# A change to a kernel

A Trainium2 kernel in Tile. Each change is traced through the code before it is run; then its result is given, and at the end why.

## The inputs

From the reference program:

~~~python
D_MODEL = 2048
BATCH = 1
SEQ = 256
DEPTH = 1
MEM_LEN = 256
HEAD_DIM = 128
MOBA_HEADS = 8
MOBA_BLOCK = 256
MOBA_TOPK = 3
MOBA_Q_CHUNK = 16
DIL_CONFIGS = ((128, 1), (512, 4), (2048, 16))
DIL_HEADS_PER_GROUP = 4
MEM_HEADS = 4
MEM_HEAD_DIM = 256
ROPE_THETA = 10000.0
RMS_EPS = 1e-6
NEG = -1e30
N_BRANCH = 3
W_A = MOBA_HEADS * HEAD_DIM
W_B_QKV = len(DIL_CONFIGS) * DIL_HEADS_PER_GROUP * HEAD_DIM
W_B_OUT = DIL_HEADS_PER_GROUP * HEAD_DIM
W_M = MEM_HEADS * MEM_HEAD_DIM
IN_SPLITS = (W_A, W_A, W_A, W_A, W_B_QKV, W_B_QKV, W_B_QKV, W_B_OUT, W_M, W_M, N_BRANCH * D_MODEL)
IN_WIDTH = sum(IN_SPLITS)
D_MIX = D_MODEL
D_LRU = D_MIX // 2
D_RET = D_MIX - D_LRU
LRU_BLOCKS = 8
LRU_BLOCK_W = D_LRU // LRU_BLOCKS
CONV_W = 4
LRU_C = 8.0
RET_HEADS = 8
RET_HD = D_RET // RET_HEADS
CHUNK = 128
ROPE_BASE = 10000.0
D_FF = ((8 * D_MODEL + 3 * 256 - 1) // (3 * 256)) * 256
EPS = 1e-6
D_IN = 2 * D_LRU + 4 * D_RET
_drawn_inputs = setup_inputs
def setup_inputs(seed=0):
    out = dict(first_inputs(seed))
    for name, value in second_inputs(seed + 1).items():
        if name != "x":
            out[name + "_2"] = value
    return out
def setup_inputs(seed=0):
    import zlib
    import numpy as np
    out = dict(_drawn_inputs(seed))
    spreads = {}
    factors = {'norm_in_g': 4.155,
     'norm_mem_g': 8.0,
     'ln1_w_2': 2.993,
     'conv_b_2': 9.186,
     'gate_a_b_2': 64.0,
     'gate_x_b_2': 64.0,
     'ret_gn_w_2': 6.805,
     'ln2_w_2': 3.998,
     'final_norm_w_2': 7.622}
    for name, (base, spread) in spreads.items():
        noise = np.random.default_rng([zlib.crc32(name.encode()), seed]).standard_normal(out[name].shape)
        drawn = base * np.exp(spread * noise) if base else spread * noise
        out[name] = __import__('jax').numpy.asarray(drawn.astype(out[name].dtype))
    for name, factor in factors.items():
        out[name] = (out[name] * factor).astype(out[name].dtype)
    return out
~~~

## The kernel

This version passes the check below.

~~~python
from collections import deque
from contextlib import ExitStack
import numpy as np
import concourse.bass as bass
import concourse.tile as tile
from concourse import mybir
from concourse._compat import with_exitstack
F32 = mybir.dt.float32
F32R = mybir.dt.float32r
AF = mybir.ActivationFunctionType
ALU = mybir.AluOpType
AX = mybir.AxisListType
P = 128
S = 256
D = 2048
NT = 2
KD = D // P
NCH = 4
EPS = 1e-6
DFF = 5632
NSLOT = 26
RBUFS = 4
TBUFS = 2
PATTERN = "SDSD"
PC = {}
_o = 0
for _n, _w in (("gmem", 16), ("gin", 16), ("gfin", 16), ("ln1", 16), ("ln2", 16), ("convw", 32),
               ("convb", 8), ("ba", 8), ("bx", 8), ("lam", 8), ("gn", 8)):
    PC[_n] = (_o, _w)
    _o += _w
NPAR = _o
CC = {}
_o = 0
for _n, _w in (("ident", 128), ("mask", 768), ("cos", 128), ("sin", 128)):
    CC[_n] = (_o, _w)
    _o += _w
NCONST = _o
@with_exitstack
def two_blocks(ctx: ExitStack, tc: tile.TileContext, x, xT, mem, memT, w_in, w_mem_kv, w_proj_a,
               w_proj_b, w_proj_m, w_out, w_in2, gaw, gxw, w_out2, w_gate, w_up, w_down,
               params, gfin_row, wfin_row, consts, decay, out):
    nc = tc.nc
    cp = ctx.enter_context(tc.tile_pool(name="cp", bufs=1))
    wp = ctx.enter_context(tc.tile_pool(name="wp", bufs=4))
    sp = ctx.enter_context(tc.tile_pool(name="sp", bufs=NSLOT))
    tp = ctx.enter_context(tc.tile_pool(name="tp", bufs=2))
    pp = ctx.enter_context(tc.tile_pool(name="pp", bufs=8, space=bass.MemoryType.PSUM))
    V = nc.vector
    A = nc.scalar
    def slot(shape, name, dt=F32):
        return sp.tile(shape, dt, tag="s4", name=name)
    def w512(name, shape=(P, 512)):
        return tp.tile(list(shape), F32, tag="w512", name=name, bufs=5)
    def small(shape, name, bufs=2):
        return tp.tile(shape, F32, tag=name, name=name, bufs=bufs)
    def f32(ap):
        return ap.bitcast(F32)
    def bank(name, shape=(P, 512)):
        return pp.tile(list(shape), F32, tag="ps", name=name)
    urgent = deque()
    queue = deque()
    done = set()
    def later(key, *pieces, q=queue):
        for i, p in enumerate(pieces):
            q.append((key if i == len(pieces) - 1 else None, p))
    def soon(key, *pieces):
        later(key, *pieces, q=urgent)
    def pause():
        pass
    def issue():
        key, piece = (urgent or queue).popleft()
        piece()
        if key is not None:
            done.add(key)
    def need(key):
        while key not in done:
            issue()
    par = cp.tile([P, NPAR], F32, name="par")
    nc.sync.dma_start(par, params)
    cst = cp.tile([P, NCONST], F32, name="cst")
    ident = cst[:, 0:P]
    mask = cst[:, CC["mask"][0]:CC["mask"][0] + 768].rearrange("p (a b) -> p a b", a=2)
    causal = mask[:, 1, 0:P]
    cosT = cst[:, CC["cos"][0]:CC["cos"][0] + 128].rearrange("p (t d) -> p t d", t=2)
    sinT = cst[:, CC["sin"][0]:CC["sin"][0] + 128].rearrange("p (t d) -> p t d", t=2)
    mhalf = cp.tile([P, 8], F32, name="mhalf")
    V.memset(mhalf, -0.5)
    def pc(name, i=0, n=1):
        o = PC[name][0] + i
        return par[:, o:o + n]
    class Lhs:
        def __init__(self):
            self.chunks = []
        def add(self, name):
            hi = slot([P, 4, S], name + "h", F32R)
            lo = slot([P, 4, S], name + "l", F32R)
            key = f"{name}#{len(done)}#{len(queue)}#{len(urgent)}#{len(self.chunks)}"
            self.chunks.append((hi, lo, key))
            return self.chunks[-1]
        def __call__(self, kt):
            hi, lo, key = self.chunks[kt // 4]
            need(key)
            return hi[:, kt % 4], lo[:, kt % 4]
    def gemm(name, w, r0, nk, col0, lhs, fine=False, tail=False, rate=1):
        ps = [bank(name) for _ in range(NT)]
        n_tail = 8 if tail else 0
        held = []
        def products(kt, t, hi, lo):
            xh, xl = lhs(kt)
            c = slice(t * P, (t + 1) * P)
            nc.tensor.matmul(ps[t], xh[:, c], hi, start=(kt == 0), stop=False)
            nc.tensor.matmul(ps[t], xh[:, c], lo, start=False, stop=False)
            nc.tensor.matmul(ps[t], xl[:, c], hi, start=False, stop=(kt == nk - 1))
        for g in range(0, nk, 4):
            n4 = min(4, nk - g)
            raw = wp.tile([P, 4, 512], F32, tag="raw", name="raw", bufs=RBUFS)
            cuts = (0, 1, 2, 4) if fine and g == 0 else (0, n4)
            if fine and g:
                lhs(g)
            for a, b in zip(cuts, cuts[1:]):
                if fine and g == 0:
                    lhs.fetch(0, a, b)
                nc.sync.dma_start(
                    raw[:, a:b],
                    w[r0 + (g + a) * P:r0 + (g + b) * P, col0:col0 + 512].rearrange("(k p) n -> p k n", p=P))
            for h in range(0, n4, 2):
                hi = wp.tile([P, 2, 512], F32R, tag="hi", name="hi")
                lo = wp.tile([P, 2, 512], F32R, tag="lo", name="lo")
                cuts = (0, 1, 2) if fine and g + h == 0 else (0, 2)
                for a, b in zip(cuts, cuts[1:]):
                    A.activation(hi[:, a:b], raw[:, h + a:h + b], AF.Copy)
                    V.tensor_tensor(out=lo[:, a:b], in0=raw[:, h + a:h + b], in1=f32(hi[:, a:b]), op=ALU.subtract)
                for k in range(2):
                    kt = g + h + k
                    if kt >= nk - n_tail:
                        held.append((kt, hi[:, k], lo[:, k]))
                        continue
                    for t in range(NT):
                        products(kt, t, hi[:, k], lo[:, k])
                for _ in range(rate):
                    if urgent or queue:
                        issue()
        for t in range(NT):
            for kt, hi, lo in held:
                products(kt, t, hi, lo)
        return ps
    FORM = {"1": 0, "2": 1, "4": 2, "5": 3, "6": 4, "3": 5, "7": 6}
    class Forms:
        def __init__(self):
            self.chunks = []
        def add(self, kind, name):
            if kind == "S":
                tiles = [[slot([P, 8, P], f"{name}{x}", F32R) for x in "hl"] for _ in range(2)]
            else:
                tiles = [slot([P, 4, S], f"{name}{x}", F32R) for x in "hl"]
                tiles.append(slot([P, 2, 4, P], f"{name}d", F32R))
            key = f"{name}#{len(done)}#{len(queue)}#{len(urgent)}#{len(self.chunks)}"
            self.chunks.append((kind, tiles, key))
            return self.chunks[-1]
        def __call__(self, q):
            need(self.chunks[q][2])
            return self.chunks[q]
    def a_tile(name, n):
        return tp.tile([P, n, P], F32, tag="pt", name=name)
    def next_forms(lhs, kind, name, src, gains):
        _, tiles, key = lhs.add(kind, name)
        def block(t, k):
            return src[:, t, k * P:(k + 1) * P]
        def piece(h):
            k1, k2 = 2 * h, 2 * h + 1
            a = a_tile("fa", 8)
            order = (((1, k1), (0, k1), (0, k2), (1, k2)) if kind == "S" else
                     ((0, k1), (1, k1), (0, k2), (1, k2)))
            ty = transposed("trm", [block(t, k) for t, k in order])
            for i, k in ((0, k1), (1, k2)):
                A.activation(flat(a[:, 2 * i:2 * i + 2]), ty[:, i * S:(i + 1) * S], AF.Copy, scale=gains[:, k:k + 1])
            if kind == "S":
                for o, i0, i1 in ((4, 0, 3), (5, 1, 4), (6, 2, 5), (7, 0, 1)):
                    V.tensor_tensor(out=a[:, o], in0=a[:, i0], in1=a[:, i1], op=ALU.subtract)
                split(tiles[h][0][:, 0:7], tiles[h][1][:, 0:7], a[:, 1:8])
            else:
                V.tensor_tensor(out=a[:, 4:6], in0=a[:, 0:4:2], in1=a[:, 1:4:2], op=ALU.subtract)
                split(flat(tiles[0][:, k1:k1 + 2]), flat(tiles[1][:, k1:k1 + 2]), flat(a[:, 0:4]))
                split(tiles[2][:, 0, k1:k1 + 2], tiles[2][:, 1, k1:k1 + 2], a[:, 4:6])
        soon(key, lambda: piece(0), lambda: piece(1))
    def gemm2(name, wa, ca, wb, cb, lhs, c11, c21):
        kinds = [c[0] for c in lhs.chunks]
        assert kinds[0] == "S" and kinds[-1] == "D"
        left = {b: 2 * kinds.count("S") + (4 * kinds.count("D") if b in "2345" else 0) for b in "1234567"}
        ps = {}
        def product(b, xh, xl, hi, lo):
            first = b not in ps
            if first:
                ps[b] = bank(name + b)
            left[b] -= 1
            nc.tensor.matmul(ps[b], xh, hi, start=first, stop=False)
            nc.tensor.matmul(ps[b], xh, lo, start=False, stop=False)
            nc.tensor.matmul(ps[b], xl, hi, start=False, stop=(left[b] == 0))
        def two_parts(src):
            hi = wp.tile([P, 2, 512], F32R, tag="hi", name="hi")
            lo = wp.tile([P, 2, 512], F32R, tag="lo", name="lo")
            split(hi, lo, src)
            return hi, lo
        def side():
            if urgent or queue:
                issue()
        def seven(tiles, ra, rb):
            def form(b, src):
                hi, lo = two_parts(src)
                for h in range(2):
                    product(b, tiles[h][0][:, FORM[b]], tiles[h][1][:, FORM[b]], hi[:, h], lo[:, h])
            b11, b21, b12, b22 = ra[:, 0::2], ra[:, 1::2], rb[:, 0::2], rb[:, 1::2]
            t1 = tp.tile([P, 2, 512], F32, tag="prob", name="t1", bufs=TBUFS)
            form("1", b11)
            V.tensor_tensor(out=t1, in0=b11, in1=b12, op=ALU.add)
            form("2", b21)
            form("5", t1)
            side()
            t3 = plus("t3", b12, b22, True)
            form("3", b22)
            t2 = plus("t2", t1, b22, True)
            side()
            form("7", t3)
            side()
            form("6", t2)
            t4 = plus("t4", t2, b21, True)
            form("4", t4)
            side()
        def direct(tiles, ra, rb, last):
            xh, xl, xd = tiles
            for raw, banks in ((ra, "24"), (rb, "53")):
                parts = []
                for h in range(2):
                    parts.append(two_parts(raw[:, 2 * h:2 * h + 2]))
                    side()
                def x(b, k, part):
                    if b == "3":
                        return xd[:, part, k]
                    t = 0 if b == "2" else 1
                    return (xh, xl)[part][:, k, t * P:(t + 1) * P]
                steps = [(b, k) for b in banks for k in range(4)] if last else [(b, k) for k in range(4) for b in banks]
                for b, k in steps:
                    hi, lo = parts[k // 2]
                    product(b, x(b, k, 0), x(b, k, 1), hi[:, k % 2], lo[:, k % 2])
        p1 = v = w = None
        for q, kind in enumerate(kinds):
            ra, rb = [wp.tile([P, 4, 512], F32, tag="raw", name="raw", bufs=RBUFS) for _ in range(2)]
            for raw, wt, c in ((ra, wa, ca), (rb, wb, cb)):
                nc.sync.dma_start(raw, wt[q * 512:(q + 1) * 512, c:c + 512].rearrange("(k p) n -> p k n", p=P))
            tiles = lhs(q)[1]
            if kind == "S":
                seven(tiles, ra, rb)
            else:
                direct(tiles, ra, rb, q == len(kinds) - 1)
            if left["1"] == 0 and p1 is None:
                p1, v, w = w512("p1"), w512("vv"), w512("ww")
                A.activation(p1, ps["1"], AF.Copy)
                V.tensor_tensor(out=v, in0=ps["6"], in1=p1, op=ALU.subtract)
                V.tensor_tensor(out=w, in0=ps["7"], in1=v, op=ALU.add)
        V.tensor_tensor(out=c11, in0=ps["2"], in1=p1, op=ALU.add)
        V.tensor_tensor(out=c21, in0=ps["4"], in1=w, op=ALU.subtract)
        V.tensor_tensor(out=v, in0=ps["5"], in1=v, op=ALU.add)
        V.tensor_tensor(out=w, in0=ps["5"], in1=w, op=ALU.add)
        V.tensor_tensor(out=v, in0=ps["3"], in1=v, op=ALU.add)
        return v, w
    def plus(name, a, b, inplace):
        if inplace:
            nc.gpsimd.dma_start(a, b, accum_op=ALU.add)
            return a
        t = tp.tile([P, 2, 512], F32, tag="prob", name=name, bufs=TBUFS)
        V.tensor_tensor(out=t, in0=a, in1=b, op=ALU.add)
        return t
    def square_sum(src, acc):
        junk = w512("junk")
        A.activation(junk, src, AF.Square, accum_out=acc)
    def rstd_from(ss, name, r=None):
        n = ss.shape[1]
        v = small([P, n], name + "v", 1)
        V.reduce_sum(v, ss, axis=AX.X)
        V.tensor_scalar(out=v, in0=v, scalar1=1.0 / D, scalar2=EPS, op0=ALU.mult, op1=ALU.add)
        if r is None:
            r = cp.tile([P, n], F32, name=name)
        nc.gpsimd.tensor_tensor(out=r, in0=v, in1=mhalf[:, 0:n], op=ALU.pow)
        return r
    def half_of(r, name):
        h = cp.tile([P, NT], F32, name=name)
        V.tensor_scalar(out=h, in0=r, scalar1=0.5, scalar2=None, op0=ALU.mult)
        return h
    def split(hi, lo, src, gain=None):
        if gain is None:
            A.activation(hi, src, AF.Copy)
            V.tensor_tensor(out=lo, in0=src, in1=f32(hi), op=ALU.subtract)
        else:
            A.activation(hi, src, AF.Copy, scale=gain)
            V.scalar_tensor_tensor(out=lo, in0=src, scalar=gain, in1=f32(hi), op0=ALU.mult, op1=ALU.subtract)
    def flat(ap):
        return ap.rearrange("p k s -> p (k s)")
    def transposed(name, blocks):
        ps = bank(name)
        for i, b in enumerate(blocks):
            nc.tensor.transpose(ps[:, i * P:(i + 1) * P], b, ident)
        return ps
    def next_lhs(lhs, name, src, gains=None, gain=None):
        hi, lo, key = lhs.add(name)
        def piece(k2):
            ty = transposed("trm", [src[:, t, (2 * k2 + k) * P:(2 * k2 + k + 1) * P]
                                    for k in range(2) for t in range(NT)])
            d = slice(2 * k2, 2 * k2 + 2)
            if gains is None:
                split(flat(hi[:, d]), flat(lo[:, d]), ty, gain)
            else:
                for k in range(2):
                    n = 2 * k2 + k
                    split(hi[:, n], lo[:, n], ty[:, k * S:(k + 1) * S], gains[:, n:n + 1])
        soon(key, lambda: piece(0), lambda: piece(1))
    def load_T(src, gname, nm, apart=False):
        lhs = Lhs()
        raws = {}
        def fetch(c, a=0, b=4):
            if c not in raws:
                raws[c] = slot([P, 4, S], nm + "raw")
            nc.sync.dma_start(raws[c][:, a:b],
                              src[c * 512 + a * P:c * 512 + b * P].rearrange("(k p) s -> p k s", p=P))
        lhs.fetch = fetch
        for c in range(NCH):
            hi, lo, key = lhs.add(f"{nm}{c}")
            def piece(c=c, hi=hi, lo=lo):
                if c or not apart:
                    fetch(c)
                for k in range(4):
                    split(hi[:, k], lo[:, k], raws[c][:, k], pc(gname, 4 * c + k))
            later(key, piece)
        return lhs
    def token_stats(src, nm, key, r, hr):
        ss = small([P, NT, NCH], nm + "ss", 1)
        def piece(c):
            t_ = slot([P, NT, 512], nm + "tok")
            nc.sync.dma_start(t_, src.rearrange("(t p) d -> p t d", p=P)[:, :, c * 512:(c + 1) * 512])
            for t in range(NT):
                square_sum(t_[:, t], ss[:, t, c:c + 1])
        def last():
            rstd_from(ss, nm + "r", r)
            if hr is not None:
                V.tensor_scalar(out=hr, in0=r, scalar1=0.5, scalar2=None, op0=ALU.mult)
        later(key, *[lambda c=c: piece(c) for c in range(NCH)], last)
    def evac_T(ps, r, dst):
        for t in range(NT):
            tmp = w512("ev")
            A.activation(tmp, ps[t], AF.Copy, scale=r[:, t:t + 1])
            def piece(t=t, tmp=tmp):
                tr = transposed("trq", [tmp[:, i * P:(i + 1) * P] for i in range(4)])
                A.activation(dst[:, :, t * P:(t + 1) * P], tr.rearrange("p (k c) -> p k c", k=4), AF.Copy)
            soon(None, piece)
    def evac_v(ps, r, name):
        dst = slot([P, NT, 512], name)
        for t in range(NT):
            A.activation(dst[:, t], ps[t], AF.Copy, scale=r[:, t:t + 1])
        return dst
    def evac_silu(ps, hr, name):
        dst = slot([P, NT, 512], name)
        for t in range(NT):
            th = w512("th")
            A.activation(th, ps[t], AF.Tanh, scale=hr[:, t:t + 1])
            V.scalar_tensor_tensor(out=dst[:, t], in0=th, scalar=1.0, in1=ps[t], op0=ALU.add, op1=ALU.mult)
        return dst
    def rope_tables(r, nm):
        cs = cp.tile([P, NT, 64], F32, name=nm + "c", tag="ropec")
        sn = cp.tile([P, NT, 64], F32, name=nm + "s", tag="ropes")
        for t in range(NT):
            V.tensor_scalar(out=cs[:, t], in0=cosT[:, t], scalar1=r[:, t:t + 1], scalar2=None, op0=ALU.mult)
            V.tensor_scalar(out=sn[:, t], in0=sinT[:, t], scalar1=r[:, t:t + 1], scalar2=None, op0=ALU.mult)
        return cs, sn
    def evac_rope(ps, tables, name):
        cs, sn = tables
        dst = slot([P, 4, S], name)
        for t in range(NT):
            src = ps[t].rearrange("p (h e d) -> p h e d", h=4, e=2)
            a = w512("ra", (P, 4, 2, 64))
            b = w512("rb", (P, 4, 2, 64))
            ct = cs[:, t].unsqueeze(1).unsqueeze(1).to_broadcast([P, 4, 2, 64])
            st = sn[:, t].unsqueeze(1).to_broadcast([P, 4, 64])
            V.tensor_tensor(out=a, in0=src, in1=ct, op=ALU.mult)
            V.tensor_tensor(out=b[:, :, 0], in0=src[:, :, 1], in1=st, op=ALU.mult)
            V.tensor_tensor(out=b[:, :, 1], in0=src[:, :, 0], in1=st, op=ALU.mult)
            V.tensor_tensor(out=a[:, :, 0], in0=a[:, :, 0], in1=b[:, :, 0], op=ALU.subtract)
            V.tensor_tensor(out=a[:, :, 1], in0=a[:, :, 1], in1=b[:, :, 1], op=ALU.add)
            def piece(t=t, a=a):
                tr = transposed("trq", [a[:, i].rearrange("p e d -> p (e d)") for i in range(4)])
                A.activation(dst[:, :, t * P:(t + 1) * P], tr.rearrange("p (k c) -> p k c", k=4), AF.Copy)
            soon(None, piece)
        return dst
    def prob_tile(name):
        return tp.tile([P, 768], F32, tag="prob", name=name, bufs=TBUFS)
    def pt_tile(name):
        return tp.tile([P, 768], F32, tag="pt", name=name)
    def inverse(l, hr, shape, name):
        rl = small(shape, name)
        V.reciprocal(rl, l)
        if len(shape) == 2:
            V.tensor_tensor(out=rl, in0=rl, in1=hr, op=ALU.mult)
        else:
            V.tensor_tensor(out=rl, in0=rl, in1=hr.unsqueeze(1).to_broadcast(shape), op=ALU.mult)
        return rl
    r_mem = cp.tile([P, NT], F32, name="r_mem")
    r_x = cp.tile([P, NT], F32, name="r_x")
    hr_x = cp.tile([P, NT], F32, name="hr_x")
    lm = load_T(memT, "gmem", "mn", apart=True)
    later(None, lambda: nc.sync.dma_start(cst, consts))
    mkT, mv, qmT, zm = [], [], [], []
    pm = [gemm("mk", w_mem_kv, 0, KD, 0, lm, fine=True)]
    token_stats(mem, "mem", "r_mem", r_mem, None)
    pm.append(gemm("mk", w_mem_kv, 0, KD, 512, lm))
    need("r_mem")
    for c in range(2):
        mkT.append(slot([P, 4, S], "mkT"))
        evac_T(pm[c], r_mem, mkT[c])
    lx = load_T(xT, "gin", "hn")
    token_stats(x, "x", "r_x", r_x, hr_x)
    for c in range(2):
        mv.append(evac_v(gemm("mv", w_mem_kv, 0, KD, 1024 + c * 512, lm), r_mem, "mv"))
    for c in range(2):
        ps = gemm("qm", w_in, 0, KD, 9216 + c * 512, lx)
        need("r_x")
        qmT.append(slot([P, 4, S], "qmT"))
        evac_T(ps, r_x, qmT[c])
    for c in range(2):
        zm.append(evac_silu(gemm("zm", w_in, 0, KD, 10240 + c * 512, lx), hr_x, "zm"))
    tabs = rope_tables(r_x, "rx")
    def mem_attention(lhs, c):
        scale = 256.0 ** -0.5
        hi, lo, key = lhs.add(f"ym{c}")
        st = {}
        def scores():
            sc = [bank("scm", (P, NT, S)) for _ in range(2)]
            for i in range(2):
                for t in range(NT):
                    for k in range(2):
                        nc.tensor.matmul(sc[i][:, t], qmT[c][:, 2 * i + k, t * P:(t + 1) * P],
                                         mkT[c][:, 2 * i + k], start=(k == 0), stop=(k == 1))
            mx = small([P, 2, NT], "mx")
            for i in range(2):
                V.reduce_max(mx[:, i], sc[i], axis=AX.X)
            nb = small([P, 2, NT], "nb")
            V.tensor_scalar(out=nb, in0=mx, scalar1=-scale, scalar2=None, op0=ALU.mult)
            l = small([P, 2, NT], "l")
            pr = tp.tile([P, 2, NT, S], F32, tag="prob", name="probm", bufs=TBUFS)
            for i in range(2):
                for t in range(NT):
                    A.activation(pr[:, i, t], sc[i][:, t], AF.Exp, scale=scale, bias=nb[:, i, t:t + 1],
                                 accum_out=l[:, i, t:t + 1])
            st["pr"] = pr
            st["rl"] = inverse(l, hr_x, [P, 2, NT], "rl")
        def turn(i):
            pr = st["pr"]
            tr = transposed("trp", [pr[:, i, t, m * P:(m + 1) * P] for m in range(2) for t in range(NT)])
            pt = pt_tile("ptm")
            A.activation(pt[:, 0:512], tr, AF.Copy)
            st["pt"] = pt
        def values(i):
            pt, rl = st["pt"], st["rl"]
            o = bank("om", (P, NT, S))
            for t in range(NT):
                for m in range(2):
                    nc.tensor.matmul(o[:, t], pt[:, m * S + t * P:m * S + (t + 1) * P],
                                     mv[c][:, m, i * S:(i + 1) * S], start=(m == 0), stop=(m == 1))
            y = w512("ym", (P, NT, S))
            for t in range(NT):
                V.scalar_tensor_tensor(out=y[:, t], in0=o[:, t], scalar=rl[:, i, t:t + 1],
                                       in1=zm[c][:, t, i * S:(i + 1) * S], op0=ALU.mult, op1=ALU.mult)
            st["y"] = y
        def finish(i):
            y = st["y"]
            ty = transposed("trm", [y[:, t, k * P:(k + 1) * P] for k in range(2) for t in range(NT)])
            d = slice(2 * i, 2 * i + 2)
            split(flat(hi[:, d]), flat(lo[:, d]), ty)
        later(None, scores)
        for i in range(2):
            later(key if i else None, lambda i=i: turn(i), lambda i=i: values(i), lambda i=i: finish(i))
    ym = Lhs()
    for c in range(2):
        mem_attention(ym, c)
    qa, ka, va, za = [], [], [], []
    for c in range(2):
        qa.append(evac_rope(gemm("qa", w_in, 0, KD, c * 512, lx), tabs, "qaT"))
        ka.append(evac_rope(gemm("ka", w_in, 0, KD, 1024 + c * 512, lx), tabs, "kaT"))
        va.append(evac_v(gemm("va", w_in, 0, KD, 2048 + c * 512, lx), r_x, "va"))
    for c in range(2):
        za.append(evac_silu(gemm("za", w_in, 0, KD, 3072 + c * 512, lx), hr_x, "za"))
    def causal_attention(hi, lo, c, hp, key):
        scale = 128.0 ** -0.5
        st = {}
        def scores():
            sc = [bank("sca") for _ in range(2)]
            for i in range(2):
                h = 2 * hp + i
                nc.tensor.matmul(sc[i][:, 0:P], qa[c][:, h, 0:P], ka[c][:, h, 0:P], start=True, stop=True)
                nc.tensor.matmul(sc[i][:, P:3 * P], qa[c][:, h, P:S], ka[c][:, h, :], start=True, stop=True)
            for i in range(2):
                for b in (0, 2):
                    blk = sc[i][:, b * P:(b + 1) * P]
                    V.tensor_tensor(out=blk, in0=blk, in1=causal, op=ALU.add)
            mx = small([P, 2, NT], "mx")
            for i in range(2):
                V.reduce_max(mx[:, i, 0:1], sc[i][:, 0:P], axis=AX.X)
                V.reduce_max(mx[:, i, 1:2], sc[i][:, P:3 * P], axis=AX.X)
            nb = small([P, 2, NT], "nb")
            V.tensor_scalar(out=nb, in0=mx, scalar1=-scale, scalar2=None, op0=ALU.mult)
            l = small([P, 2, NT], "l")
            pr = prob_tile("proba")
            for i in range(2):
                for t, (b, e) in enumerate(((0, P), (P, 3 * P))):
                    A.activation(pr[:, i * 384 + b:i * 384 + e], sc[i][:, b:e], AF.Exp, scale=scale,
                                 bias=nb[:, i, t:t + 1], accum_out=l[:, i, t:t + 1])
            st["pr"] = pr
            st["rl"] = inverse(l, hr_x, [P, 2, NT], "rl")
            st["pt"] = pt_tile("pta")
        def turn(i):
            pr, pt = st["pr"], st["pt"]
            tr = transposed("trp", [pr[:, i * 384 + b * P:i * 384 + (b + 1) * P] for b in range(3)])
            A.activation(pt[:, i * 384:(i + 1) * 384], tr[:, 0:384], AF.Copy)
        def values():
            pt, rl = st["pt"], st["rl"]
            o = bank("oa", (P, 2, NT, P))
            for i in range(2):
                hc = slice((2 * hp + i) * P, (2 * hp + i + 1) * P)
                pb = pt[:, i * 384:(i + 1) * 384]
                nc.tensor.matmul(o[:, i, 0], pb[:, 0:P], va[c][:, 0, hc], start=True, stop=True)
                nc.tensor.matmul(o[:, i, 1], pb[:, P:2 * P], va[c][:, 0, hc], start=True, stop=False)
                nc.tensor.matmul(o[:, i, 1], pb[:, 2 * P:3 * P], va[c][:, 1, hc], start=False, stop=True)
            y = w512("ya", (P, 2, NT, P))
            for i in range(2):
                h = 2 * hp + i
                for t in range(NT):
                    V.scalar_tensor_tensor(out=y[:, i, t], in0=o[:, i, t], scalar=rl[:, i, t:t + 1],
                                           in1=za[c][:, t, h * P:(h + 1) * P], op0=ALU.mult, op1=ALU.mult)
            st["y"] = y
        def finish():
            y = st["y"]
            ty = transposed("trm", [y[:, i, t] for i in range(2) for t in range(NT)])
            d = slice(2 * hp, 2 * hp + 2)
            split(flat(hi[:, d]), flat(lo[:, d]), ty)
        later(key, scores, lambda: turn(0), lambda: turn(1), values, finish)
    ya = Lhs()
    for c in range(2):
        hi, lo, key = ya.add(f"ya{c}")
        for hp in range(2):
            causal_attention(hi, lo, c, hp, key if hp else None)
    merged = [slot([P, NT, 512], f"mg{c}") for c in range(NCH)]
    def branch(gcol, w_proj, nk, lhs, first):
        for c in range(NCH):
            pg = gemm("gate", w_in, 0, KD, 11264 + gcol * D + c * 512, lx)
            th = tp.tile([P, NT, 512], F32, tag="thg", name="thg", bufs=1)
            for t in range(NT):
                A.activation(th[:, t], pg[t], AF.Tanh, scale=hr_x[:, t:t + 1])
            pp = gemm("proj", w_proj, 0, nk, c * 512, lhs)
            for t in range(NT):
                if first:
                    V.scalar_tensor_tensor(out=merged[c][:, t], in0=th[:, t], scalar=1.0, in1=pp[t],
                                           op0=ALU.add, op1=ALU.mult)
                else:
                    tmp = w512("br")
                    V.scalar_tensor_tensor(out=tmp, in0=th[:, t], scalar=1.0, in1=pp[t],
                                           op0=ALU.add, op1=ALU.mult)
                    V.tensor_tensor(out=merged[c][:, t], in0=merged[c][:, t], in1=tmp, op=ALU.add)
            yield c
    for _ in branch(2, w_proj_m, 8, ym, True):
        pass
    qb, kb, vb = [], [], []
    for g in range(3):
        qb.append(evac_rope(gemm("qb", w_in, 0, KD, 4096 + g * 512, lx), tabs, "qbT"))
        kb.append(evac_rope(gemm("kb", w_in, 0, KD, 5632 + g * 512, lx), tabs, "kbT"))
        vb.append(evac_v(gemm("vb", w_in, 0, KD, 7168 + g * 512, lx), r_x, "vb"))
    zb = evac_silu(gemm("zb", w_in, 0, KD, 8704, lx), hr_x, "zb")
    def dilated_attention(hi, lo, j, key):
        scale = 128.0 ** -0.5
        st = {}
        pts = [None, None]
        def scores(t):
            if t == 0:
                st["l"] = small([P, NT], "lb")
            sc = {k + 1 - t: bank("scb") for k in range(t + 1)}
            for k in range(t + 1):
                d = k + 1 - t
                for g in range(3):
                    nc.tensor.matmul(sc[d][:, g * P:(g + 1) * P], qb[g][:, j, t * P:(t + 1) * P],
                                     kb[g][:, j, k * P:(k + 1) * P], start=True, stop=True)
            b = 1 - t
            for d in range(b, 2):
                V.tensor_tensor(out=sc[d][:, 0:384], in0=sc[d][:, 0:384], in1=mask[:, d], op=ALU.add)
            mx = small([P, 2], "mxb")
            for d in range(b, 2):
                V.reduce_max(mx[:, d:d + 1], sc[d][:, 0:384], axis=AX.X)
            if t:
                V.tensor_tensor(out=mx[:, 1:2], in0=mx[:, 0:1], in1=mx[:, 1:2], op=ALU.max)
            nb = small([P, 1], "nbb")
            V.tensor_scalar(out=nb, in0=mx[:, 1:2], scalar1=-scale, scalar2=None, op0=ALU.mult)
            pr = prob_tile("probb")
            ls = small([P, 2], "lsb")
            for d in range(b, 2):
                A.activation(pr[:, d * 384:(d + 1) * 384], sc[d][:, 0:384], AF.Exp, scale=scale, bias=nb,
                             accum_out=ls[:, d:d + 1] if t else st["l"][:, t:t + 1])
            if t:
                V.tensor_tensor(out=st["l"][:, 1:2], in0=ls[:, 0:1], in1=ls[:, 1:2], op=ALU.add)
            st["pr"] = pr
            pts[t] = pt_tile("ptb")
        def turn(t, d):
            pr, pt = st["pr"], pts[t]
            tr = transposed("trp", [pr[:, d * 384 + g * P:d * 384 + (g + 1) * P] for g in range(3)])
            A.activation(pt[:, d * 384:(d + 1) * 384], tr[:, 0:384], AF.Copy)
        def values():
            rl = inverse(st["l"], hr_x, [P, NT], "rlb")
            o = bank("ob")
            for t in range(NT):
                mm = [(k + 1 - t, g, k) for k in range(t + 1) for g in range(3)]
                for n, (d, g, k) in enumerate(mm):
                    nc.tensor.matmul(o[:, t * P:(t + 1) * P], pts[t][:, d * 384 + g * P:d * 384 + (g + 1) * P],
                                     vb[g][:, k, j * P:(j + 1) * P], start=(n == 0), stop=(n == len(mm) - 1))
            y = w512("yb", (P, NT, 256))
            for t in range(NT):
                V.scalar_tensor_tensor(out=y[:, t, 0:P], in0=o[:, t * P:(t + 1) * P], scalar=rl[:, t:t + 1],
                                       in1=zb[:, t, j * P:(j + 1) * P], op0=ALU.mult, op1=ALU.mult)
            st["y"] = y
        def finish():
            y = st["y"]
            ty = transposed("trm", [y[:, t, 0:P] for t in range(NT)])
            split(hi[:, j], lo[:, j], ty[:, 0:S])
        later(key, lambda: scores(0), lambda: turn(0, 1), lambda: scores(1), lambda: turn(1, 0),
              lambda: turn(1, 1), values, finish)
    yb = Lhs()
    hi, lo, key = yb.add("yb")
    for j in range(4):
        dilated_attention(hi, lo, j, key if j == 3 else None)
    for _ in branch(0, w_proj_a, 8, ya, False):
        pass
    mg = Lhs()
    for c in branch(1, w_proj_b, 4, yb, False):
        next_lhs(mg, f"mgT{c}", merged[c], gain=0.5)
    gg = cp.tile([P, 16], F32, name="gg")
    V.tensor_tensor(out=gg, in0=pc("gfin", 0, 16), in1=pc("ln1", 0, 16), op=ALU.mult)
    x1 = []
    lu = Lhs()
    ss1 = small([P, NT, NCH], "ss1", 1)
    ss2 = small([P, NT, NCH], "ss2", 1)
    for c in range(NCH):
        xr = slot([P, NT, 512], "xres")
        nc.sync.dma_start(xr, x.rearrange("(t p) d -> p t d", p=P)[:, :, c * 512:(c + 1) * 512])
        gf = w512("gfb")
        nc.sync.dma_start(gf, gfin_row[:, c * 512:(c + 1) * 512].to_broadcast([P, 512]))
        ps = gemm("wo", w_out, 0, KD, c * 512, mg)
        x1c = slot([P, NT, 512], f"x1{c}")
        for t in range(NT):
            V.tensor_tensor(out=x1c[:, t], in0=ps[t], in1=xr[:, t], op=ALU.add)
        next_lhs(lu, f"u{c}", x1c, gains=gg[:, 4 * c:4 * c + 4])
        def piece(c=c, x1c=x1c, gf=gf):
            for t in range(NT):
                square_sum(x1c[:, t], ss1[:, t, c:c + 1])
                V.tensor_tensor(out=x1c[:, t], in0=x1c[:, t], in1=gf, op=ALU.mult)
                square_sum(x1c[:, t], ss2[:, t, c:c + 1])
        later(f"x1s{c}", piece)
        x1.append(x1c)
    r1 = cp.tile([P, NT], F32, name="r1")
    rr = cp.tile([P, NT], F32, name="rr")
    hrr = cp.tile([P, NT], F32, name="hrr")
    def between():
        rstd_from(ss1, "r1", r1)
        v2 = small([P, NT], "v2", 1)
        V.reduce_sum(v2, ss2, axis=AX.X)
        V.tensor_tensor(out=v2, in0=v2, in1=r1, op=ALU.mult)
        V.tensor_tensor(out=v2, in0=v2, in1=r1, op=ALU.mult)
        V.tensor_scalar(out=v2, in0=v2, scalar1=1.0 / D, scalar2=EPS, op0=ALU.mult, op1=ALU.add)
        r2 = small([P, NT], "r2", 1)
        nc.gpsimd.tensor_tensor(out=r2, in0=v2, in1=mhalf[:, 0:NT], op=ALU.pow)
        V.tensor_tensor(out=rr, in0=r1, in1=r2, op=ALU.mult)
        V.tensor_scalar(out=hrr, in0=rr, scalar1=0.5, scalar2=None, op0=ALU.mult)
    later("rr", between)
    c8 = cp.tile([P, 8], F32, name="c8")
    nc8 = cp.tile([P, 8], F32, name="nc8")
    nba = cp.tile([P, 8], F32, name="nba")
    hbx = cp.tile([P, 8], F32, name="hbx")
    wa = slot([P, 8, P], "wa")
    wx = slot([P, 8, P], "wx")
    def lru_params():
        nc.sync.dma_start(wa, gaw.rearrange("n c d -> c n d"))
        nc.sync.dma_start(wx, gxw.rearrange("n c d -> c n d"))
        lam = pc("lam", 0, 8)
        e_ = cp.tile([P, 8], F32, name="lam_e")
        V.scalar_tensor_tensor(out=e_, in0=lam, scalar=-1.0, in1=lam, op0=ALU.mult, op1=ALU.max)
        A.activation(e_, e_, AF.Exp, scale=-1.0)
        den = cp.tile([P, 8], F32, name="lam_d")
        V.tensor_scalar(out=den, in0=e_, scalar1=2.0, scalar2=None, op0=ALU.add)
        V.reciprocal(den, den)
        z_ = cp.tile([P, 8], F32, name="lam_z")
        V.tensor_tensor(out=z_, in0=e_, in1=den, op=ALU.mult)
        z2 = cp.tile([P, 8], F32, name="lam_z2")
        V.tensor_tensor(out=z2, in0=z_, in1=z_, op=ALU.mult)
        pl = cp.tile([P, 8], F32, name="lam_p")
        V.tensor_scalar(out=pl, in0=z2, scalar1=1.0 / 17.0, scalar2=None, op0=ALU.mult)
        for k in range(7, 0, -1):
            V.scalar_tensor_tensor(out=pl, in0=pl, scalar=1.0 / (2 * k + 1), in1=z2, op0=ALU.add, op1=ALU.mult)
        V.scalar_tensor_tensor(out=pl, in0=pl, scalar=1.0, in1=z_, op0=ALU.add, op1=ALU.mult)
        mn = cp.tile([P, 8], F32, name="lam_m")
        V.tensor_scalar(out=mn, in0=lam, scalar1=0.0, scalar2=8.0, op0=ALU.min, op1=ALU.mult)
        V.scalar_tensor_tensor(out=c8, in0=pl, scalar=-16.0, in1=mn, op0=ALU.mult, op1=ALU.add)
        V.tensor_scalar(out=nc8, in0=c8, scalar1=-1.0, scalar2=None, op0=ALU.mult)
        V.tensor_scalar(out=nba, in0=pc("ba", 0, 8), scalar1=-1.0, scalar2=None, op0=ALU.mult)
        V.tensor_scalar(out=hbx, in0=pc("bx", 0, 8), scalar1=0.5, scalar2=None, op0=ALU.mult)
    def lru(ps, c):
        u = slot([P, 4, S], f"lu{c}")
        a = slot([P, 4, S], f"la{c}")
        q = slot([P, 4, S], f"lq{c}")
        tk = []
        for t in range(NT):
            tmp = w512("ev")
            A.activation(tmp, ps[t], AF.Copy, scale=rr[:, t:t + 1])
            tk.append(tmp)
        def conv(k2):
            tr = transposed("trc", [tk[t][:, (2 * k2 + k) * P:(2 * k2 + k + 1) * P]
                                    for k in range(2) for t in range(NT)])
            for k in range(2):
                n = 2 * k2 + k
                b = 4 * c + n
                xs = tr[:, k * S:(k + 1) * S]
                V.tensor_scalar(out=u[:, n], in0=xs, scalar1=pc("convw", 24 + b), scalar2=pc("convb", b),
                                op0=ALU.mult, op1=ALU.add)
                for s in range(1, 4):
                    V.scalar_tensor_tensor(out=u[:, n, s:S], in0=xs[:, 0:S - s], scalar=pc("convw", (3 - s) * 8 + b),
                                           in1=u[:, n, s:S], op0=ALU.mult, op1=ALU.add)
        def gates(n):
            b = 4 * c + n
            pg = bank("pg", (P, 2, S))
            nc.tensor.matmul(pg[:, 0], wa[:, b], u[:, n], start=True, stop=True)
            nc.tensor.matmul(pg[:, 1], wx[:, b], u[:, n], start=True, stop=True)
            r_ = tp.tile([P, S], F32, tag="lr", name="lr", bufs=1)
            A.activation(r_, pg[:, 0], AF.Exp, scale=-1.0, bias=nba[:, b:b + 1])
            i_ = w512("li", (P, S))
            A.activation(i_, pg[:, 1], AF.Tanh, scale=0.5, bias=hbx[:, b:b + 1])
            V.tensor_scalar(out=r_, in0=r_, scalar1=1.0, scalar2=None, op0=ALU.add)
            V.reciprocal(r_, r_)
            V.scalar_tensor_tensor(out=u[:, n], in0=i_, scalar=1.0, in1=u[:, n], op0=ALU.add, op1=ALU.mult)
            def decays():
                A.activation(a[:, n], r_, AF.Exp, scale=c8[:, b:b + 1])
                A.activation(r_, r_, AF.Tanh, scale=nc8[:, b:b + 1])
                V.tensor_tensor(out=q[:, n], in0=a[:, n], in1=a[:, n], op=ALU.mult)
                V.scalar_tensor_tensor(out=q[:, n], in0=q[:, n], scalar=1.0, in1=r_, op0=ALU.add, op1=ALU.mult)
            queue.extendleft(((None, pause), (None, decays), (None, pause)))
        def root():
            A.activation(q, q, AF.Sqrt)
        def scan(n):
            V.tensor_tensor(out=q[:, n], in0=q[:, n], in1=u[:, n], op=ALU.mult)
            V.tensor_tensor_scan(out=u[:, n], data0=a[:, n], data1=q[:, n], initial=0.0, op0=ALU.mult, op1=ALU.add)
        later(f"lru{c}", lambda: conv(0), pause, lambda: conv(1), pause, *[lambda n=n: gates(n) for n in range(4)], root,
              *[lambda n=n: scan(n) for n in range(4)])
        return u
    later("lrup", lru_params)
    hl = []
    for c in range(2):
        ps = gemm("lx", w_in2, 0, KD, c * 512, lu)
        need("rr")
        hl.append(lru(ps, c))
    dec = slot([P, 4, S], "dec0"), slot([P, 4, S], "dec1")
    for i in range(2):
        nc.sync.dma_start(dec[i], decay[:, 4 * i:4 * i + 4])
    tabs2 = rope_tables(rr, "rr")
    on = []
    def retention(c):
        onc = slot([P, NT, 512], f"on{c}")
        for hp in range(2):
            st = {}
            def scores(hp=hp, st=st):
                sT = prob_tile("sret")
                sc = [bank("scr") for _ in range(2)]
                for i in range(2):
                    h = 2 * hp + i
                    nc.tensor.matmul(sc[i][:, 0:S], rk[c][:, h, 0:P], rq[c][:, h, :], start=True, stop=True)
                    nc.tensor.matmul(sc[i][:, S:S + P], rk[c][:, h, P:S], rq[c][:, h, P:S], start=True, stop=True)
                for i in range(2):
                    h = 2 * hp + i
                    V.tensor_tensor(out=sT[:, i * 384:i * 384 + S], in0=sc[i][:, 0:S], in1=dec[c][:, h], op=ALU.mult)
                    V.tensor_tensor(out=sT[:, i * 384 + S:(i + 1) * 384], in0=sc[i][:, S:S + P],
                                    in1=dec[c][:, h, 0:P], op=ALU.mult)
                st["s"] = sT
            def values(hp=hp, st=st):
                sT = st["s"]
                o = bank("or", (P, 2, NT, P))
                for i in range(2):
                    hc = slice((2 * hp + i) * P, (2 * hp + i + 1) * P)
                    s_ = sT[:, i * 384:(i + 1) * 384]
                    nc.tensor.matmul(o[:, i, 0], s_[:, 0:P], rv[c][:, 0, hc], start=True, stop=True)
                    nc.tensor.matmul(o[:, i, 1], s_[:, P:S], rv[c][:, 0, hc], start=True, stop=False)
                    nc.tensor.matmul(o[:, i, 1], s_[:, S:S + P], rv[c][:, 1, hc], start=False, stop=True)
                bs = small([P, 4, 6], "bn")
                mvv = small([P, 4, 2], "mvv")
                for i in range(2):
                    for t in range(NT):
                        V.bn_stats(bs[:, 2 * i + t], o[:, i, t])
                        V.bn_aggr(mvv[:, 2 * i + t], bs[:, 2 * i + t])
                rs = small([P, 4], "rs")
                V.tensor_scalar(out=rs, in0=mvv[:, :, 1], scalar1=EPS, scalar2=None, op0=ALU.add)
                nc.gpsimd.tensor_tensor(out=rs, in0=rs, in1=mhalf[:, 0:4], op=ALU.pow)
                V.tensor_tensor(out=rs.rearrange("p (i t) -> p i t", i=2), in0=rs.rearrange("p (i t) -> p i t", i=2),
                                in1=hrr.unsqueeze(1).to_broadcast([P, 2, NT]), op=ALU.mult)
                for i in range(2):
                    h = 2 * hp + i
                    for t in range(NT):
                        V.tensor_scalar(out=onc[:, t, h * P:(h + 1) * P], in0=o[:, i, t],
                                        scalar1=mvv[:, 2 * i + t, 0:1], scalar2=rs[:, 2 * i + t:2 * i + t + 1],
                                        op0=ALU.subtract, op1=ALU.mult)
            later(f"on{c}" if hp else None, scores, pause, values)
        return onc
    rq, rk, rv = [], [], []
    for c in range(2):
        rq.append(evac_rope(gemm("rq", w_in2, 0, KD, 2048 + c * 512, lu), tabs2, "rqT"))
        rk.append(evac_rope(gemm("rk", w_in2, 0, KD, 3072 + c * 512, lu), tabs2, "rkT"))
        rv.append(evac_v(gemm("rv", w_in2, 0, KD, 4096 + c * 512, lu), rr, "rv"))
        on.append(retention(c))
    y2 = Lhs()
    GC = 0.7978845608028654
    def gelu_branch(c):
        ps = gemm("lg", w_in2, 0, KD, 1024 + c * 512, lu)
        gl = slot([P, NT, 512], "gl")
        for t in range(NT):
            g = gl[:, t]
            A.activation(g, ps[t], AF.Copy, scale=rr[:, t:t + 1])
            g2 = w512("g2")
            A.activation(g2, ps[t], AF.Square, scale=rr[:, t:t + 1])
            V.tensor_scalar(out=g2, in0=g2, scalar1=0.044715, scalar2=1.0, op0=ALU.mult, op1=ALU.add)
            V.tensor_tensor(out=g2, in0=g2, in1=g, op=ALU.mult)
            A.activation(g2, g2, AF.Tanh, scale=GC)
            V.scalar_tensor_tensor(out=g, in0=g2, scalar=1.0, in1=g, op0=ALU.add, op1=ALU.mult)
        hi, lo, key = y2.add(f"yl{c}")
        def piece(k2):
            need(f"lru{c}")
            ty = transposed("trm", [gl[:, t, (2 * k2 + k) * P:(2 * k2 + k + 1) * P]
                                    for k in range(2) for t in range(NT)])
            d = slice(2 * k2, 2 * k2 + 2)
            y = w512("yl")
            V.scalar_tensor_tensor(out=y, in0=flat(hl[c][:, d]), scalar=0.25, in1=ty, op0=ALU.mult, op1=ALU.mult)
            split(flat(hi[:, d]), flat(lo[:, d]), y)
        later(key, pause, pause, lambda: piece(0), lambda: piece(1))
    for c in range(2):
        gelu_branch(c)
    for c in range(2):
        sz = evac_silu(gemm("rg", w_in2, 0, KD, 5120 + c * 512, lu), hrr, "rsz")
        need(f"on{c}")
        for t in range(NT):
            V.tensor_tensor(out=sz[:, t], in0=sz[:, t], in1=on[c][:, t], op=ALU.mult)
        soon(None, pause)
        next_lhs(y2, f"yr{c}", sz, gains=pc("gn", 4 * c, 4))
    h1 = x1
    lu2 = Forms()
    ss3 = small([P, NT, NCH], "ss3", 1)
    for c in range(NCH):
        ps = gemm("wo2", w_out2, 0, KD, c * 512, y2)
        for t in range(NT):
            V.scalar_tensor_tensor(out=h1[c][:, t], in0=h1[c][:, t], scalar=r1[:, t:t + 1], in1=ps[t],
                                   op0=ALU.mult, op1=ALU.add)
        next_forms(lu2, PATTERN[c], f"u2{c}", h1[c], pc("ln2", 4 * c, 4))
        def piece(c=c):
            for t in range(NT):
                square_sum(h1[c][:, t], ss3[:, t, c:c + 1])
        later(f"h1s{c}", piece)
    r3 = cp.tile([P, NT], F32, name="r3")
    hr3 = cp.tile([P, NT], F32, name="hr3")
    hr33 = cp.tile([P, NT], F32, name="hr33")
    def r3_piece():
        rstd_from(ss3, "r3", r3)
        V.tensor_scalar(out=hr3, in0=r3, scalar1=0.5, scalar2=None, op0=ALU.mult)
        V.tensor_tensor(out=hr33, in0=hr3, in1=r3, op=ALU.mult)
    later("r3", r3_piece)
    parts = ((0, 4), (4, 4), (8, 3))
    ss4 = [small([P, 1, NCH], f"ss4{t}", 1) for t in range(NT)]
    ot = out.rearrange("(t p) d -> p t d", p=P)
    def finish_tile(t, r4):
        for c in range(NCH):
            if c % 2:
                V.tensor_scalar(out=h1[c][:, t], in0=h1[c][:, t], scalar1=r4, scalar2=None, op0=ALU.mult)
            else:
                A.activation(h1[c][:, t], h1[c][:, t], AF.Copy, scale=r4)
            (nc.sync if c % 2 else nc.scalar).dma_start(ot[:, t, c * 512:(c + 1) * 512], h1[c][:, t])
    for f0, nf in parts:
        ff = Lhs()
        for f in range(f0, f0 + nf):
            sg = tp.tile([P, NT, 512], F32, tag="thg", name="sg", bufs=1)
            ups = gemm2("gu", w_gate, f * 512, w_up, f * 512, lu2, sg[:, 0], sg[:, 1])
            need("r3")
            for t in range(NT):
                th = w512("th")
                A.activation(th, sg[:, t], AF.Tanh, scale=hr3[:, t:t + 1])
                V.scalar_tensor_tensor(out=sg[:, t], in0=th, scalar=1.0, in1=sg[:, t], op0=ALU.add, op1=ALU.mult)
                V.scalar_tensor_tensor(out=sg[:, t], in0=ups[t], scalar=hr33[:, t:t + 1], in1=sg[:, t],
                                       op0=ALU.mult, op1=ALU.mult)
            next_lhs(ff, f"ff{f}", sg)
        final = f0 + nf == 11
        for c in range(NCH):
            if final:
                fw = w512("fwb")
                nc.sync.dma_start(fw, wfin_row[:, c * 512:(c + 1) * 512].to_broadcast([P, 512]))
            ps = gemm("fd", w_down, f0 * 512, 4 * nf, c * 512, ff, tail=(final and c == NCH - 1))
            for t in range(NT):
                V.tensor_tensor(out=h1[c][:, t], in0=h1[c][:, t], in1=ps[t], op=ALU.add)
                if final:
                    square_sum(h1[c][:, t], ss4[t][:, 0, c:c + 1])
                    if c == NCH - 1:
                        r4 = rstd_from(ss4[t], f"r4{t}")
                    V.tensor_tensor(out=h1[c][:, t], in0=h1[c][:, t], in1=fw, op=ALU.mult)
                    if c == NCH - 1:
                        finish_tile(t, r4)
    assert not queue and not urgent
def _constants():
    f = np.float32
    c = np.zeros((P, NCONST), f)
    c[:, 0:P] = np.eye(P, dtype=f)
    i = np.arange(P)[:, None]
    j = np.arange(P)[None, :]
    neg = f(-1e30)
    m = np.zeros((P, 2, 3, P), f)
    m[:, 0, 0] = np.where(j >= i, 0, neg)
    m[:, 1, 0] = np.where(j <= i, 0, neg)
    for g, d in ((1, 4), (2, 16)):
        res = (i - j) % d == 0
        m[:, 0, g] = np.where(res, 0, neg)
        m[:, 1, g] = np.where(res & (j <= i), 0, neg)
    c[:, CC["mask"][0]:CC["mask"][0] + 768] = m.reshape(P, 768)
    inv = f(10000.0) ** (-np.arange(64, dtype=f) / f(64))
    ang = (np.arange(S, dtype=f)[:, None] * inv[None, :]).astype(f)
    for name, fn in (("cos", np.cos), ("sin", np.sin)):
        c[:, CC[name][0]:CC[name][0] + 128] = fn(ang).astype(f).reshape(2, P, 64).transpose(1, 0, 2).reshape(P, 128)
    h = np.arange(8, dtype=np.float64)
    lg = np.log1p(-np.exp2(-5.0 - h))
    dlt = (np.arange(S)[None, :] - np.arange(P)[:, None]).astype(np.float64)
    dec = np.where(dlt[:, None, :] >= 0, np.exp(lg[None, :, None] * np.maximum(dlt, 0)[:, None, :]), 0.0) * (128.0 ** -0.5)
    return c, np.ascontiguousarray(dec.astype(f))
_OUTS = [((1, 256, 2048), 'float32')]
def kernel(**inputs):
    import concourse.bacc as _bacc
    from concourse.bass_utils import run_bass_kernel_spmd as _run
    a = {k: np.asarray(v) for k, v in inputs.items()}
    def cols(v):
        return v.reshape(-1, P).T
    params = np.concatenate([
        cols(a["norm_mem_g"]), cols(a["norm_in_g"]), cols(a["norm_final_g"]), cols(a["ln1_w_2"]), cols(a["ln2_w_2"]),
        cols(a["conv_w_2"]), cols(a["conv_b_2"]), cols(a["gate_a_b_2"]), cols(a["gate_x_b_2"]),
        cols(a["lru_lambda_2"]), cols(a["ret_gn_w_2"])], axis=1)
    consts, decay = _constants()
    x2, m2 = a["x"][0], a["mem"][0]
    ins = {
        "x": x2, "xT": x2.T, "mem": m2, "memT": m2.T, "w_in": a["w_in"][0], "w_mem_kv": a["w_mem_kv"][0],
        "w_proj_a": a["w_proj_a"][0], "w_proj_b": a["w_proj_b"][0], "w_proj_m": a["w_proj_m"][0],
        "w_out": a["w_out"][0], "w_in2": a["w_in_2"][0], "gaw": a["gate_a_w_2"][0], "gxw": a["gate_x_w_2"][0],
        "w_out2": a["w_out_2"][0], "w_gate": a["w_ffn_gate_2"][0], "w_up": a["w_ffn_up_2"][0],
        "w_down": a["w_ffn_down_2"][0], "params": params, "gfin_row": a["norm_final_g"].reshape(1, D),
        "wfin_row": a["final_norm_w_2"].reshape(1, D), "consts": consts, "decay": decay,
    }
    nc = _bacc.Bacc("TRN2", target_bir_lowering=False, num_devices=1)
    arrays, args = {}, []
    for name, v in ins.items():
        v = np.ascontiguousarray(v)
        arrays[f"in_{name}_dram"] = v
        args.append(nc.dram_tensor(f"in_{name}_dram", v.shape, mybir.dt.from_np(v.dtype), kind="ExternalInput").ap())
    o = nc.dram_tensor("out_0_dram", (S, D), F32, kind="ExternalOutput").ap()
    with tile.TileContext(nc) as tc:
        two_blocks(tc, *args, o)
    r = _run(nc, [arrays], core_ids=[0])
    return r.results[0]["out_0_dram"].reshape(1, S, D)
~~~

## The check

Each version is built for the chip and then run in the instruction-level simulator with its race detector on. The run must end, and the outputs must be finite and agree with the reference within bounds. A version can fail by a data race, a semaphore race, a deadlock, NaN or inf, wrong values, a read of memory that it has not written, or a refusal by the build. The simulator fills memory that was never written with NaN and refuses most reads of bytes that still belong to an earlier tile. Tile gives a tile its slot at its first write; tiles of one tag take their slots in the order in which the code first writes them, while other ready work may be reordered; a deadlock over slots is found when the kernel is built. The race detector takes semaphore waits and drains, with what follows from them, as order. Queue order serves between TensorE's matmuls and transposes, except in the row-tile case below; on another engine it does not order a compute instruction's write after an earlier compute instruction's read, whatever the distance. It also counts as data races, when nothing orders them, two engines on one PSUM bank and 32-partition quadrant, reads included; two matmuls from different row tiles of one tiling mode into one bank and quadrant; and two Pool instructions in which different Q7 cores both read or both write the same 16 partitions, the cores being counted from each operand's start partition. A wait on an engine's compute instruction covers its earlier compute instructions. Most reads of SBUF or PSUM bytes last written under another tensor's name are refused, padding included.

## Change 1, to the kernel above

~~~diff
--- before.py
+++ after.py
@@ -21,7 +21,7 @@
 NSLOT = 26
 RBUFS = 4
 TBUFS = 2
-PATTERN = "SDSD"
+PATTERN = "SDDD"
 PC = {}
 _o = 0
 for _n, _w in (("gmem", 16), ("gin", 16), ("gfin", 16), ("ln1", 16), ("ln2", 16), ("convw", 32),
@@ -216,14 +216,14 @@
             form("2", b21)
             form("5", t1)
             side()
-            t3 = plus("t3", b12, b22, True)
+            t3 = plus("t3", b12, b22)
             form("3", b22)
-            t2 = plus("t2", t1, b22, True)
+            t2 = plus("t2", t1, b22)
             side()
             form("7", t3)
             side()
             form("6", t2)
-            t4 = plus("t4", t2, b21, True)
+            t4 = plus("t4", t2, b21)
             form("4", t4)
             side()
         def direct(tiles, ra, rb, last):
@@ -263,10 +263,7 @@
         V.tensor_tensor(out=w, in0=ps["5"], in1=w, op=ALU.add)
         V.tensor_tensor(out=v, in0=ps["3"], in1=v, op=ALU.add)
         return v, w
-    def plus(name, a, b, inplace):
-        if inplace:
-            nc.gpsimd.dma_start(a, b, accum_op=ALU.add)
-            return a
+    def plus(name, a, b):
         t = tp.tile([P, 2, 512], F32, tag="prob", name=name, bufs=TBUFS)
         V.tensor_tensor(out=t, in0=a, in1=b, op=ALU.add)
         return t
~~~

### Trace

**1. The diff, in order.**
- `PATTERN = "SDDD"`: chunk 2 of `lu2` changes from S to D. This touches tag `s4`, the counts in `left`, and the moment `p1`, `vv`, `ww` (tag `w512`) are written.
- In `seven`, `t3`, `t2` and `t4` come from `plus` without `inplace`.
- `plus` loses the GpSimd accumulating DMA. It now always takes a new `[P, 2, 512]` tile of tag `prob` (`bufs=TBUFS`, 2) and adds on VectorE.

**2. Slots of tag `s4`.** An S chunk takes 2×2 = 4 tiles of `[P, 8, P]`. A D chunk takes two `[P, 4, S]` and one `[P, 2, 4, P]`, which is 3. Each is 1024 fp32, or 4 KiB per partition. The old pattern used 4+3+4+3 = 14 and the new one uses 4+3+3+3 = 13. With `h1` (4) and one `ff` of four chunks (8) the total is 25 of 26. The next part's `ff` can take slots as the old one's `fd` readers finish. Pressure falls by one.

**3. Which form each chunk gets.** `next_forms(lu2, PATTERN[c], ...)` builds chunk 2 with the D branch. Its order is `(0,k1),(1,k1),(0,k2),(1,k2)`. The difference `a[:, 0:4:2] - a[:, 1:4:2]` is token tile 0 minus token tile 1 for both k. All eight blocks of each of the three D tiles are written: `k1:k1+2` is 0:2, then 2:4. `gemm2` reads `kinds` from the same `lhs.chunks`, so consumer and producer agree, and the assertion (first S, last D) holds.

**4. Accumulation counts.** With one S and three D, `left` is 2 for banks 1, 6, 7 and 2 + 12 = 14 for 2, 3, 4, 5.
- q=0: each `form` makes two products, so 1, 6, 7 reach 0 and get `stop`. The others drop to 12.
- q=1 and q=2: four products for each of 2, 4, 5, 3, leaving 8 and then 4.
- q=3: `last` is true, the steps go bank by bank, and each bank ends at 0 on its final product.

`start` is set only when `b not in ps`, always inside q=0. Each group has its own bank, so no `first_mm` clears another group's bits.

**5. Is `p1` evacuated too early?** The test `left["1"] == 0 and p1 is None` is now met after q=0 rather than q=2. By then `seven` has issued `form("7")` and `form("6")` completely, so `ps["1"]`, `ps["6"]`, `ps["7"]` are final. No D chunk writes them: `direct` uses banks "24" and "53". Tile's dependencies order the reads behind the matmuls.

**6. Does holding `p1`, `vv`, `ww` through three D chunks starve `w512`?** The tag has 5 slots, so 2 remain. Side pieces during the first `gemm2` are `next_forms` (tag `pt`), `h1s` pieces and `r3`. Each `h1s` piece writes two `junk` tiles, each with its own activation as only accessor, so each frees at once. Later, `next_lhs` pieces use no `w512`. The two `th` tiles come after `gemm2`, and the next `p1` follows readers that do not wait on it. No cycle.

**7. Values of the combination.** The D products add x0·gate to bank 2, x1·gate to bank 4, x1·up to bank 5 and (x0−x1)·up to bank 3. Then `c11 = ps2 + p1`, `c21 = ps4 - w`, the second output is `ps5 + w`, and the first is `ps3 + ps5 + v`. D contributions come out as x0·gate, x1·gate, x1·up and x0·up. The S part keeps the same sums: `t3 = b12+b22`, `t2 = t1+b22`, `t4 = t2+b21`. Formerly the DMA altered `b12` and `t1` in place; now both stay intact. `form("5", t1)` sees b11+b12 as before.

**8. Can two `prob` slots hold four tiles?** One run of `seven`:
- `t1` takes slot A and `t3` takes slot B.
- `t2` reads `t1`, so A cannot be free before its add runs. It therefore needs B, released only when `t3`'s accessors finish.
- `t3`'s readers are the activation and subtraction in `form("7", t3)`, which the code writes after `t2`.

Does this close a cycle? The split of `form("7")` reads only `t3` and writes a `hi`/`lo` pair. Those tags have 4 slots, and forms 1, 2, 5, 3, 7 come in that order. The fifth pair needs form 1's matmuls, which depend on raw data and bank "1". Nothing there depends on `t2`. In this kernel Tile fixes first-write order only within a tag, so the scheduler may put the form 7 split ahead of the `t2` add on VectorE. `t3` then frees B, and `t2` takes B. `t4` needs a slot: A is free, since `t1`'s last reader was the `t2` add.

**9. Could the side pieces block that path?** Two `side()` calls stand between `t2` and form 7's neighbours. `trm` takes a `ps` slot between banks. Seven product banks plus one make eight, and a `trm` frees after the reads in its own piece. Form 7's split needs no PSUM slot at all. No piece left in the queues writes `prob`: the attention and retention pieces were drained through `need("on...")` and `Lhs` keys. No `prob` tile slips between `t3` and `t2`.

**10. Next run of `seven`.** There is one per `gemm2`. The new `t1` takes B after form 6's split and the `t4` add. The new `t3` takes A after form 4's split. Both predecessors are independent of the new tiles.

**11. Legality and ordering of the adds.** `b12`, `b22`, `b21` are strided SBUF views `[P, 2, 512]` fp32, the output is SBUF fp32, and all start at partition 0, so the Trainium skill's quadrant hazard does not arise. Neighbouring adds and splits on VectorE share tracked tiles, so read-after-write gets semaphores from Tile. The removed DMA takes its waits with it, but the bytes it wrote have no remaining reader expecting them. Tile size 1024 fp32 equals `probm`'s, so the tag does not grow.

**12. Weighing.** No wrong count, stale read or unordered access appears. The riskiest point is `t2` waiting for `t3`'s slot with `TBUFS = 2`. It closes because `form("7", t3)` depends on nothing held by `t2` and may be scheduled first. What remains is the chance that the scheduler cannot make that reorder, which would appear as a deadlock at build. The forecast is a pass.

Verdict before the run: it passes the check (chance of passing: 77 in 100).

### Result

The version passed the check. It also gave the right result on a Trainium2 chip.

## Why change 1 passed

A near version deadlocked:

~~~text
DeadlockException: Deadlock detected!
Tile ff3l_12500 (needed by I-12527, InstTensorTensor from kernel.py::292) is waiting for a slot of tag 's4' of pool 'sp' (bufs=26); all of that tag's slots are held by ff0h_11455, ff0l_11456, ff1h_11803, ff1l_11804, ff2h_12151, ff2l_12152, ff3h_12499, u20h_10551, u20h_10553, u20l_10552, u20l_10554, u21h_10727, u21h_10729, u21l_10728, u21l_10730, u22h_10903, u22h_10905, u22l_10904, u22l_10906, u23d_11081, u23h_11079, u23l_11080, x10_7552, x11_7727, x12_7902, x13_8077.
[cut]
~~~

From that version to this one:

~~~diff
--- before.py
+++ after.py
@@ -22,5 +22,5 @@
 RBUFS = 4
 TBUFS = 2
-PATTERN = "SSSD"
+PATTERN = "SDDD"
 PC = {}
 _o = 0
@@ -217,12 +217,12 @@
             form("5", t1)
             side()
-            t3 = plus("t3", b12, b22, True)
+            t3 = plus("t3", b12, b22)
             form("3", b22)
-            t2 = plus("t2", t1, b22, True)
+            t2 = plus("t2", t1, b22)
             side()
             form("7", t3)
             side()
             form("6", t2)
-            t4 = plus("t4", t2, b21, True)
+            t4 = plus("t4", t2, b21)
             form("4", t4)
             side()
@@ -264,8 +264,5 @@
         V.tensor_tensor(out=v, in0=ps["3"], in1=v, op=ALU.add)
         return v, w
-    def plus(name, a, b, inplace):
-        if inplace:
-            nc.gpsimd.dma_start(a, b, accum_op=ALU.add)
-            return a
+    def plus(name, a, b):
         t = tp.tile([P, 2, 512], F32, tag="prob", name=name, bufs=TBUFS)
         V.tensor_tensor(out=t, in0=a, in1=b, op=ALU.add)
~~~

The place where this could most easily have broken is tag `s4`, with `NSLOT = 26`. While a four-chunk `ff` is built, `h1` holds 4 tiles, `ff` needs 4×2 = 8, and `lu2` keeps all its forms. An S chunk in `Forms.add` takes 4 tiles and a D chunk takes 3.

`PATTERN = "SDDD"` gives 4+3+3+3 = 13, so 25 in all. The near version's "SSSD" gives 15, so 27. Its message shows exactly that: 15 `u2…` tiles, 4 `x1…` tiles and 7 `ff…` tiles fill 26 slots, and `ff3l` finds none. The `lu2`, `h1` and `ff` tiles are all still needed later, so no slot can come free. The kernel before the change, "SDSD", sat at exactly 26.

The rule is in the code (`bufs=NSLOT`), and the message confirms it.

The new `prob` tiles were the second risk with `TBUFS = 2`: `t2` must wait for `t3`'s slot, whose readers in `form("7", t3)` are written later. That form reads nothing from `t2`, so it can run first. The pass shows that the builder finds such an order. The near version used the accumulating DMA and says nothing about this part.

The trace in hindsight. Step 2 decided it: it counted 13 form tiles, 4 `h1` tiles and 8 `ff` tiles, 25 of 26, which is the count that the near version breaks with 27. Step 8 closed the riskiest new slot wait, `t2` behind `t3`, through the independence of `form("7", t3)`. Step 12 left open whether the scheduler would make that reorder, and the build settles it. The chip run also gave the right result, which agrees with the sums in steps 4 and 7.

To carry over. When a change alters the mix of chunk kinds that share one slot tag, add up all tiles of that tag alive at the fullest moment against `bufs`. Where it adds tiles to a two-slot tag, check that the readers of the tile holding the slot do not depend on the waiting tile.
